# A change to a kernel

A Trainium2 kernel in raw Bass. Each change is traced through the code before it is run; then its result is given, and at the end why.

## The inputs

From the reference program:

~~~python
D_MODEL = 1024
BATCH = 1
SEQ = 4096
DEPTH = 1
N_MIXERS = 2
GRID_W = 64
N_FOURIER_GROUPS = 4
FOURIER_GROUP_DIM = D_MODEL // N_FOURIER_GROUPS
N_HEADS = 16
HEAD_DIM = D_MODEL // N_HEADS
WIN_ROWS = 8
WIN_COLS = 16
N_EXPERTS = 32
N_GROUPS = 4
EXPERTS_PER_GROUP = N_EXPERTS // N_GROUPS
TOP_K = 2
D_EXPERT = D_MODEL // 2
ROUTE_BLOCK = 256
DEEPNORM_ALPHA = (2 * DEPTH) ** 0.25
DEEPNORM_BETA = (8 * DEPTH) ** -0.25
LN_EPS = 1e-5
N_FOURIER_LAYERS = (DEPTH + N_MIXERS - 1) // N_MIXERS
N_NA_LAYERS = DEPTH // N_MIXERS
kernel_name = 'hybrid_fnet_natten_grouped_moe_deepnorm'
_drawn_inputs = setup_inputs
def setup_inputs(seed: int = 0) -> dict:
    key = jax.random.key(seed)
    ks = jax.random.split(key, 14)
    f32 = jnp.float32
    def nrm(k, shape, scale):
        return jax.random.normal(k, shape, f32) * scale
    d_inv = D_MODEL ** -0.5
    return {
        'x': nrm(ks[0], (BATCH, SEQ, D_MODEL), 1.0),
        'fourier_w_in': nrm(ks[1], (N_FOURIER_LAYERS, D_MODEL, D_MODEL), d_inv),
        'fourier_w_out': nrm(ks[2], (N_FOURIER_LAYERS, D_MODEL, D_MODEL), d_inv * DEEPNORM_BETA),
        'na_w_qkv': nrm(ks[3], (N_NA_LAYERS, D_MODEL, 3 * D_MODEL), d_inv),
        'na_rpb': nrm(ks[4], (N_NA_LAYERS, N_HEADS, 2 * WIN_ROWS - 1, 2 * WIN_COLS - 1), 0.02),
        'na_w_out': nrm(ks[5], (N_NA_LAYERS, D_MODEL, D_MODEL), d_inv * DEEPNORM_BETA),
        'router_w': nrm(ks[6], (D_MODEL, N_EXPERTS), d_inv),
        'router_b': nrm(ks[7], (N_EXPERTS,), 0.01),
        'expert_w_gate': nrm(ks[8], (DEPTH, N_EXPERTS, D_MODEL, D_EXPERT), d_inv),
        'expert_w_up': nrm(ks[9], (DEPTH, N_EXPERTS, D_MODEL, D_EXPERT), d_inv),
        'expert_w_down': nrm(ks[10], (DEPTH, N_EXPERTS, D_EXPERT, D_MODEL), D_EXPERT ** -0.5 * DEEPNORM_BETA),
        'ln_g': 1.0 + nrm(ks[11], (DEPTH, 2, D_MODEL), 0.02),
        'ln_b': nrm(ks[12], (DEPTH, 2, D_MODEL), 0.02),
    }
def setup_inputs(seed=0):
    import zlib
    import numpy as np
    out = dict(_drawn_inputs(seed))
    spreads = {}
    factors = {}
    for name, (base, spread) in spreads.items():
        noise = np.random.default_rng([zlib.crc32(name.encode()), seed]).standard_normal(out[name].shape)
        drawn = base * np.exp(spread * noise) if base else spread * noise
        out[name] = __import__('jax').numpy.asarray(drawn.astype(out[name].dtype))
    for name, factor in factors.items():
        out[name] = (out[name] * factor).astype(out[name].dtype)
    return out
~~~

## The kernel

This version passes the check below. Parts that the changes do not touch are left out, as marked.

~~~python
from contextlib import ExitStack
import numpy as np
import concourse.bass as bass
from concourse import mybir
P = 128
S, D = 4096, 1024
N2 = S // P
GROUP_DIM = 256
NG = D // GROUP_DIM
CH = D // P
HALF = 512
E, EG, EPG = 32, 4, 8
F = 512
FC = F // P
PAIRS = P // 2
# ... lines 16 to 21 stand in the diff
FB = 4
ARENA = 16512
ALPHA = 2.0 ** 0.25
EPS = 1e-5
F32 = mybir.dt.float32
F32R = mybir.dt.float32r
I32 = mybir.dt.int32
# ... lines 29 to 31 left out
ds = bass.ds
def shape_constants():
# ... lines 34 to 70 left out
    before = (np.arange(P)[:, None] < np.arange(P)[None, :]) * 1.0
# ... lines 72 to 78 left out
    at, cols, off = {}, [], 0
    for name, a in parts:
        a = a.reshape(P, -1)
        at[name] = (off, off + a.shape[1])
# ... lines 83 to 86 left out
def own_wait(eng, sem, value, gate):
    eng.wait_ge(sem, value)
    eng.sem_inc(gate, 1)
PASSES = ((0, 0), (0, 1), (1, 0))
class Steps:
    def __init__(self, eng, sem):
        self.eng, self.sem, self.start, self.k = eng, sem, 0, 0
    def begin(self, start):
        self.start, self.k = start, 0
    def link(self, ins):
        self.k += 1
        ins.then_inc(self.sem, 1)
        self.eng.wait_ge(self.sem, self.start + self.k)
# ... lines 100 to 103 left out
def is_first(g, n=1):
    return isinstance(g, int) and g < n
# ... lines 106 to 109 left out
def tr_base(g):
    if isinstance(g, int) and g >= GROUPS - 1:
        return 8 * g if g == GROUPS - 1 else 8 * (GROUPS - 1) + 4
    return 8 * g + 4
def bcast(v, n):
    return bass.AP(v.tensor, v.offset, [[0, n]] + [list(d) for d in v.ap])
def rep_mid(v, n):
    return bass.AP(v.tensor, v.offset, [list(v.ap[0]), [0, n]] + [list(d) for d in v.ap[1:]])
def rep_last(v, n):
    return bass.AP(v.tensor, v.offset, [list(d) for d in v.ap] + [[0, n]])
def trunk_kernel(nc, x, w_in, w_out, router_w, router_b, w_gate, w_up, w_down, ln_g, ln_b,
# ... lines 121 to 128 stand in the diff
            return t[:, :]
        class Row:
            def __init__(self, kib, end):
                self.byte, self.end = int(kib * 1024), int(end * 1024)
            def take(self, name, cols, dt=F32):
                self.byte, lo = self.byte + (cols * 4 + 31) // 32 * 32, self.byte
                assert self.byte <= self.end, name
                return at(name, lo / 1024, cols, dt)
        def sem(name):
            return ctx.enter_context(nc.semaphore(name))
        A = [at("a_hi", 0, CH * D, F32R), at("a_lo", 32, CH * D, F32R)]
        B = [at("b_hi", 64, CH * D, F32R), at("b_lo", 96, CH * D, F32R)]
# ... lines 141 to 157 left out
        cmp = at("cmp", 176, D)[0:1, :].rearrange("p (e j) -> p e j", e=E)
        grow = Row(192, 200)
        rw, m2s = grow.take("rw", CH * E), grow.take("m2s", 2 * 2 * P)
        wgu = [[at(f"wgu{b}_{n}", kib, 2 * CH * F, F32R).rearrange("p (m c f) -> p m c f", m=2, c=CH)
                for n, kib in (("hi", lo), ("lo", lo + 32))] for b, lo in enumerate((0, 128))]
        wd = [at(f"wd_{n}", kib, FC * D, F32R).rearrange("p (c f) -> p c f", c=FC)
              for n, kib in (("hi", 64), ("lo", 80))]
        mxT = [at(f"mxT_{n}", kib, D, F32R).rearrange("p (c n) -> p c n", c=CH)
               for n, kib in (("hi", 96), ("lo", 100))]
        hidT = [at(f"hidT_{n}", kib, F, F32R).rearrange("p (c n) -> p c n", c=FC)
                for n, kib in (("hi", 104), ("lo", 106))]
# ... lines 169 to 194 stand in the diff
                return v.rearrange("p (a b) -> p a b", a=dims[0])
            if len(dims) == 3:
                return v.rearrange("p (a b c) -> p a b c", a=dims[0], b=dims[1])
            return v
        lnst, lnmv = small("lnst", FB, 2, 6), small("lnmv", FB, 2)
        lnstd, lnrs, lnsh = small("lnstd", FB), small("lnrs", FB), small("lnsh", FB)
        sc, sel, sel2, eq, rank, msum = (small(n, 2, E) for n in ("sc", "sel", "sel2", "eq", "rank", "msum"))
        onehot = [small("onehot0", 2, E), small("onehot1", 2, E)]
        top = [small("top0", 2, EG), small("top1", 2, EG)]
# ... lines 204 to 209 stand in the diff
            return cst[:, lo:hi]
        f1, ident, before, ones = (cview(n) for n in ("f1", "ident", "before", "ones"))
        first, firstg, ebase, steps = (cview(n) for n in ("first", "firstg", "ebase", "steps"))
# ... lines 213 to 220 stand in the diff
        w_out_s = w_out_t.rearrange("p (c n) -> p c n", c=CH)
        fold = fold_t.rearrange("p (m c g n) -> p m c g n", m=2, c=CH, g=NG)
        foldq = fold_t.rearrange("p (m q n) -> p m q n", m=2, n=P)
# ... lines 224 to 230 left out
        rows = rows_t.rearrange("p (b s d) -> p b s d", b=2, s=2)
        hT = hT_t.rearrange("p (c n) -> p c n", c=CH)
        xrow_s = xrow.rearrange("p (d c) -> p c d", c=CH)
        pairs = [ctx.enter_context(nc.psum_tensor(f"ps{i}", [P, D], F32)) for i in range(4)]
        bank = [pairs[i // 2][:, (i % 2) * HALF:(i % 2 + 1) * HALF] for i in range(8)]
        psP, psQ, psX, psR = pairs
        psG, psY, psX0, psX1 = bank[0], pairs[1], bank[4], bank[5]
        psU = bank[1][:, 0:F // 2], bank[7][:, 0:F // 2]
        psH = bank[6][:, 0:2 * P], bank[0][:, 0:2 * P]
        c_in = sem("c_in")
        rb_in = sem("rb_in")
        wo_in, wi_in = sem("wo_in"), sem("wi_in")
        folded_e, folded_o = sem("folded_e"), sem("folded_o")
        x_in = [sem("x_in0"), sem("x_in1")]
        y1_out = [sem("y1_out0"), sem("y1_out1")]
        job_ps, job_act, job_dve = sem("job_ps"), sem("job_act"), sem("job_dve")
        yt_in = [sem("yt_in0"), sem("yt_in1")]
        rows_in = [sem("rows_in0"), sem("rows_in1")]
        xj_ps, xj_ev = sem("xj_ps"), sem("xj_ev")
        q_ps, p_ps, q_ev, p_ev, q_used = (sem(n) for n in ("q_ps", "p_ps", "q_ev", "p_ev", "q_used"))
# ... lines 251 to 258 stand in the diff
        dve_gate, pool_gate = sem("dve_gate"), sem("pool_gate")
        edge_ok, edge_read, edge_zero = sem("edge_ok"), sem("edge_read"), sem("edge_zero")
        tab_ok = sem("tab_ok")
# ... lines 262 to 268 stand in the diff
            sem(n) for n in ("silu_ok", "hida_ok", "hidb_ok", "h0_ps", "h1_ps", "hh_ev", "hl_ev"))
# ... lines 270 to 277 stand in the diff
        JOB_AB = JOB_S1 + 2 * N2
        AB_JOBS = 4 * CH
        def phase0_dst(j):
            h = slice(j % 2 * HALF, (j % 2 + 1) * HALF)
# ... lines 282 to 287 left out
        def ab_dst(j, part):
            return (A, B)[j // 16][part][:, j % 16 // 2, j % 2 * HALF:(j % 2 + 1) * HALF]
        def s2_src(jj):
            return psX[:, (jj % 2) * HALF:(jj % 2 + 1) * HALF].rearrange(
                "p (c q m n) -> p c q m n", c=2, q=2, m=2)
        def s2_dst(part, m, jj):
            return xt[part][:, m, 2 * jj:2 * jj + 2, :].rearrange("p c (q n) -> p c q n", q=2)
# ... lines 295 to 300 stand in the diff
                hi = eng.value_load(tstart[0:1, ds(2 * i + b + 1, 1)], min_val=2, max_val=MAX_TILES)
                tile(lo, 2 * i + b, b, lo, 0, last)
                tile(lo + 1, 2 * i + b, b, lo, 1, last)
                with eng.If(hi > lo + 2):
                    with eng.Fori(lo + 2, hi) as t:
                        tile(t, 2 * i + b, b, lo, 2, last)
            with eng.Fori(0, E // 2 - 1) as i:
                for b in range(2):
                    expert(i, b)
            expert(E // 2 - 1, 0)
            expert(E // 2 - 1, 1, last=True)
        block = ctx.enter_context(nc.Block())
        @block.sync
        def _(sp):
            for b in range(2):
                sp.sem_inc(y1_out[b], 16)
            sp.dma_start(cst[:, :], consts).then_inc(c_in, 16)
            sp.dma_start(w_out_s, w_out.rearrange("(c p) n -> p c n", p=P)).then_inc(wo_in, 16)
            sp.dma_start(w_in_s, w_in.rearrange("(c p) n -> p c n", p=P)).then_inc(wi_in, 16)
            x_v = x.rearrange("(p n) d -> p n d", n=N2)
            def load_x(i, b):
                sp.dma_start(xch[:, b], x_v[:, ds(4 * i + 2 * b, 2), :]).then_inc(x_in[b], 16)
            load_x(0, 0)
            load_x(0, 1)
# ... lines 325 to 333 stand in the diff
                sp.dma_start(yd[:, ds(4 * i + 2 * b, 2), :], ych[:, b]).then_inc(y1_out[b], 16)
            STEPS = N2 // 4
            with sp.Fori(0, STEPS - 1) as i:
                for b in range(2):
                    sp.wait_ge(job_ps, JOB_S1 + 8 * i + 4 * b + 4)
# ... lines 339 to 342 left out
            for b in range(2):
                sp.wait_ge(y1_out[b], 16 * STEPS + 16)
            def load_yt(g, i, b, first=False):
                if not first:
                    sp.wait_ge(xj_ps, s2_base(g - 2) + 4)
                sp.dma_start(yt[:, b], yd_v[:, ds(2 * g, 2), :]).then_inc(yt_in[b], 16)
                sp.dma_start(m2t[:, b], m2[:, ds(2 * g, 2), :]).then_inc(yt_in[b], 16)
            yd_v = yd.rearrange("(q a) n d -> (a n) q d", a=4)
# ... lines 351 to 357 stand in the diff
            sp.dma_start(rwv, router_w.rearrange("(c p) e -> p c e", p=P)).then_inc(rb_in, 16)
            sp.dma_start(lng[:, :], bcast(ln_g[0], P)).then_inc(ln_in, 16)
            sp.dma_start(lnb[:, :], bcast(ln_b[0], P)).then_inc(ln_in, 16)
# ... lines 361 to 363 left out
            with sp.Fori(1, GROUPS // 2 - 1) as i:
# ... lines 365 to 367 left out
            for b in range(2):
                store_h(GROUPS - 2 + b, b)
# ... lines 370 to 397 stand in the diff
                for b in range(FB):
                    load_fin(FB * i + b, i, b)
        @block.tensor
        def _(pe):
# ... lines 402 to 478 left out
            def second_stage(g, i, b):
                base_j = s2_base(g)
                pe.wait_ge(yt_in[b], 32 * i + 32)
                for jj in range(4):
# ... lines 483 to 488 left out
                    for c in range(2):
                        for q in range(2):
                            lo = (jj % 2) * HALF + c * 256 + q * P
# ... lines 492 to 496 left out
            def product(g, m, ps, w, free, done, edge_row=False):
# ... lines 498 to 511 left out
                mm.then_inc(done, 1)
            def turn_rows(g, b, base_j):
                for s in range(2):
                    pe.wait_ge(h_ok, 2 * g + 1 + s)
                    for hh in range(2):
# ... lines 517 to 520 left out
                        for c in range(4):
                            lo = (jj % 2) * HALF + c * P
# ... lines 523 to 527 left out
                    if s == 0 and not is_first(g):
                        pe.wait_ge(sg_ok, g)
# ... lines 530 to 532 left out
                    mm.then_inc(lg_ps, 1)
            def ranks(g):
                pe.wait_ge(m_ok, g + 1)
# ... lines 536 to 540 left out
                nc.tensor.matmul(r2, ones, msum[:, 1], start=False, stop=True).then_inc(rk_ps, 1)
# ... lines 542 to 566 left out
            pe.sem_inc(x1_ps, 1)
            pe.sem_inc(y1_ps, 1)
            pe.wait_ge(p_ev, GROUPS)
            pe.wait_ge(q_ev, GROUPS)
            pe.wait_ge(xj_ev, tr_base(GROUPS) + 4)
            pe.wait_ge(tab_ok, 1)
            def turn_x(half, done):
# ... lines 574 to 577 left out
                mm.then_inc(done, 1)
            def turn_hidden(half, done):
# ... lines 580 to 582 left out
                mm.then_inc(done, 1)
# ... lines 584 to 590 left out
            def tile(t, e, b, lo, kind, last):
# ... lines 592 to 600 left out
                pe.wait_ge(xrow_in, 16 * t + 32)
                turn_x(0, x0_ps)
                pe.wait_ge(hidb_ok, t + 1)
                turn_hidden(1, h1_ps)
                turn_x(1, x1_ps)
                pe.wait_ge(wlo_ok, PIECES * e + PIECES)
                pe.wait_ge(ya_ok, t + 1)
                pe.wait_ge(yd_ok, t + 1)
                for h in range(2):
                    cols = slice(h * HALF, (h + 1) * HALF)
                    for n, (l, r) in enumerate(PASSES):
                        if h == 0 and n != 1:
                            pe.wait_ge(hh_ev if n == 0 else hl_ev, 2 * t + 2)
                        for c in range(FC):
                            mm = nc.tensor.matmul(psY[:, cols], hidT[l][:, c, :],
# ... lines 616 to 619 left out
            pe.wait_ge(xrow_in, 16)
            turn_x(0, x0_ps)
            turn_x(1, x1_ps)
            expert_tiles(pe, tile)
        @block.scalar
        def _(act):
            def empty(dst, src, j):
                act.wait_ge(job_ps, j + 1)
                nc.scalar.copy(dst, src).then_inc(job_act, 1)
# ... lines 629 to 642 left out
            for j in range(AB_JOBS):
                act.wait_ge(ab_ps, j + 1)
                nc.scalar.copy(ab_dst(j, 0), bank[j % 8]).then_inc(ab_hi, 1)
# ... lines 646 to 651 left out
            def empty_turn(base_j, g):
                for jj in range(4):
                    act.wait_ge(xj_ps, base_j + jj + 1)
                    if jj == 2 or (jj == 0 and not is_first(g)):
                        act.wait_ge(lg_ps, 2 * g + jj // 2)
                    hh = jj % 2
                    nc.scalar.copy(hT[:, 4 * hh:4 * hh + 4, :].rearrange("p c n -> p (c n)"),
                                   psX[:, (jj % 2) * HALF:(jj % 2 + 1) * HALF]).then_inc(xj_ev, 1)
            def scores(g):
                act.wait_ge(lg_ps, 2 * g + 2)
                if not is_first(g):
                    act.wait_ge(dest_ok, g)
                nc.scalar.activation(sc.rearrange("p s e -> p (s e)"), psR[:, 0:2 * E],
                                     ACT.Sigmoid).then_inc(sg_ok, 1)
            def group(g, b, last=False):
# ... lines 667 to 669 left out
                nc.scalar.copy(qs, psQ[:, :]).then_inc(q_ev, 1)
# ... lines 671 to 676 left out
                nc.scalar.activation(lnstd[:, 0:2], lnmv[:, 0:2, 1], ACT.Sqrt, bias=eps_c).then_inc(std_ok, 1)
                act.wait_ge(nrm_ok, g + 1)
                for s in range(2):
                    nc.scalar.activation(rows[:, b, s, :], rows[:, b, s, :], ACT.Identity,
                                         bias=lnsh[:, s:s + 1], scale=lnrs[:, s:s + 1]
# ... lines 682 to 685 left out
            nc.scalar.copy(edge[0][:, :, 0], xt[0][:, 1, :, 0].bitcast(F32)).then_inc(edge_read, 1)
            act.wait_ge(edge_read, 1)
            act.wait_ge(xl_ev, 4)
            nc.scalar.copy(xt[0][:, 1, :, 0], zer[:, 0:CH]).then_inc(edge_ok, 1)
# ... lines 690 to 698 left out
            def split(e, j, dst):
                act.wait_ge(wraw_in[j % SLOTS], 16 * (PIECES // SLOTS * e + j // SLOTS + 1))
                nc.scalar.copy(dst, wraw[:, j % SLOTS, :]).then_inc(whi_ok, 1)
# ... lines 702 to 704 left out
            def turn_x(t):
                for half, ps, done in ((0, psX0, x0_ps), (1, psX1, x1_ps)):
                    act.wait_ge(done, t + 1 + half)
                    nc.scalar.copy(mxT[0][:, 4 * half:4 * half + 4, :].rearrange("p c n -> p (c n)"),
                                   ps).then_inc(xh_ev, 1)
            def tile(t, e, b, lo, kind, last):
                if kind == 0:
                    act.wait_ge(y1_ps, lo + 1)
# ... lines 713 to 716 left out
                if kind < 2 and not last:
                    split_gu(e + 1, 1 - b, range(4 * kind, 4 * kind + 2))
                for half, done in ((0, h0_ps), (1, h1_ps)):
                    act.wait_ge(done, t + 1)
                    nc.scalar.copy(hidT[0][:, 2 * half:2 * half + 2, :].rearrange("p c n -> p (c n)"),
                                   psH[half]).then_inc(hh_ev, 1)
                turn_x(t + 1)
# ... lines 724 to 769 stand in the diff
            dve.wait_ge(wi_in, 16)
            nc.vector.tensor_tensor(foldq[:, 0, :, 1:P], w_in_g[:, :, 1:P],
                                    w_in_g[:, :, GROUP_DIM - 1:P:-1], ALU.add).then_inc(folded_e, 1)
# ... lines 773 to 812 left out
            def rows_ready(g, b, i):
# ... lines 814 to 830 left out
                nc.vector.scalar_tensor_tensor(lnsh[:, 0:2], lnmv[:, 0:2, 0], -1.0, lnrs[:, 0:2],
                                               ALU.mult, ALU.mult).then_inc(nrm_ok, 1)
                for s in range(2):
                    dve.wait_ge(hn_ok, 2 * g + s + 1)
                    nc.vector.tensor_tensor(rows[:, b, s, :], rows[:, b, s, :], lng[:, :],
                                            ALU.mult).then_inc(hg_ok, 1)
# ... lines 837 to 840 left out
            def choose(g):
                dve.wait_ge(sg_ok, g + 1)
# ... lines 843 to 857 left out
                link(nc.vector.tensor_reduce(gmax, gsum, AX, ALU.max))
                link(nc.vector.tensor_tensor(geq, gsum, rep_last(gmax, EG), ALU.is_equal))
                link(nc.vector.tensor_tensor(geq, geq, rep_mid(firstg, 2), ALU.mult))
                link(nc.vector.tensor_reduce(gmax, geq, AX, ALU.max))
                link(nc.vector.tensor_tensor(geq, rep_mid(firstg, 2), rep_last(gmax, EG), ALU.is_equal))
                for k in range(2):
                    link(nc.vector.tensor_tensor(grp(onehot[k]), grp(onehot[k]), rep_last(geq, EPG),
                                                 ALU.mult))
                nc.vector.tensor_tensor(msum, onehot[0], onehot[1], ALU.add).then_inc(m_ok, 1)
            def place(g):
                for k in range(2):
# ... lines 869 to 876 stand in the diff
                    rep_mid(base[:, :], 2), ALU.add))
                link(nc.vector.tensor_tensor(base[:, :], base[:, :],
                                             psR[:, HALF + 2 * E:HALF + 3 * E], ALU.add))
                link(nc.vector.tensor_tensor(rank, rank, rep_mid(ebase, 2), ALU.add))
                for k in range(2):
# ... lines 882 to 892 stand in the diff
                    choose(g - 2)
                    place(g - 2)
                    assert step.k == ROUTE_STEPS, step.k
                if not (isinstance(g, int) and g == GROUPS - 1):
                    empty_s2(g + 1)
                rows_ready(g, b, i)
                if not is_first(g, 2):
                    assert step.k == ROUTE_STEPS + ROWS_STEPS
# ... lines 901 to 926 left out
            nc.vector.tensor_copy(tstart[0:1, :], cum[0:1, :]).then_inc(tab_ok, 1)
# ... lines 928 to 935 left out
            def turn_x(t):
                for half, ps in ((0, psX0), (1, psX1)):
                    hi, lo = (mxT[n][:, 4 * half:4 * half + 4, :].rearrange("p c n -> p (c n)")
                              for n in range(2))
                    dve.wait_ge(xh_ev, 2 * t + half + 1)
                    nc.vector.tensor_tensor(lo, ps, hi.bitcast(F32), ALU.subtract).then_inc(xlo_ev, 1)
            def tile(t, e, b, lo_t, kind, last):
# ... lines 943 to 947 left out
                for half, done, ok in ((0, ua_ps, hida_ok), (1, ub_ps, hidb_ok)):
                    cols = slice(half * F // 2, (half + 1) * F // 2)
                    dve.wait_ge(done, t + 1)
                    if half == 0:
                        dve.wait_ge(silu_ok, t + 1)
                    nc.vector.tensor_tensor(hid[:, cols], sgate[:, cols], psU[half],
                                            ALU.mult).then_inc(ok, 1)
                for half in range(2):
                    hi, lo = (hidT[n][:, 2 * half:2 * half + 2, :].rearrange("p c n -> p (c n)")
                              for n in range(2))
                    dve.wait_ge(hh_ev, 2 * t + half + 1)
                    nc.vector.tensor_tensor(lo, psH[half],
                                            hi.bitcast(F32), ALU.subtract).then_inc(hl_ev, 1)
                turn_x(t + 1)
# ... lines 962 to 969 stand in the diff
            dve.wait_ge(ln2_in, 32)
            def invert(t, b):
                dve.wait_ge(fstd_ok, t + 1)
# ... lines 973 to 1017 stand in the diff
                                    w_in_g[:, :, GROUP_DIM - 1:P:-1], ALU.subtract).then_inc(folded_o, 1)
# ... lines 1019 to 1025 stand in the diff
                for s in range(2):
                    pool.indirect_dma_start(
                        rows[:, b, s, :], None, x,
                        bass.IndirectOffsetOnAxis(ap=rowg[:, 2 * b + s:2 * b + s + 1], axis=0)
                    ).then_inc(rows_in[b], 16)
# ... lines 1031 to 1038 stand in the diff
                        pool.indirect_dma_start(
                            lists, bass.IndirectOffsetOnAxis(ap=desti[:, 2 * s + k:2 * s + k + 1], axis=0),
                            payg[:, 4 * s + 2 * k:4 * s + 2 * k + 2], None).then_inc(list_out, 16)
            def shift(g, b):
                for s in range(2):
                    pool.wait_ge(hg_ok, 2 * g + s + 1)
                    nc.gpsimd.tensor_tensor(rows[:, b, s, :], rows[:, b, s, :], lnb[:, :],
                                            ALU.add).then_inc(h_ok, 1)
            def group(g, b, i):
                fetch(g, i, b)
                if not is_first(g, 2):
# ... lines 1050 to 1059 stand in the diff
                for b in range(2):
                    group(2 * i + b, b, i)
            for b in range(2):
# ... lines 1063 to 1103 stand in the diff
                nc.gpsimd.tensor_tensor(fin_r[:, b, :], fin_r[:, b, :], lnb2,
                                        ALU.add).then_inc(fh_ok, 1)
                if not is_first(i):
                    own_wait(pool, fin_out[b], 16 * i, pool_gate)
                nc.gpsimd.tensor_copy(rowg[:, b:b + 1], rowix[:, ds(t, 1)]).then_inc(rowg_ok, 1)
                pool.wait_ge(fh_ok, t + 1)
                own_wait(pool, rowg_ok, GROUPS + t + 1, pool_gate)
                pool.indirect_dma_start(
                    out, bass.IndirectOffsetOnAxis(ap=rowg[:, b:b + 1], axis=0),
                    fin_r[:, b, :], None).then_inc(fin_out[b], 16)
            for b in range(FB):
# ... lines 1115 to 1118 left out
            for b in range(FB):
                pool.wait_ge(fin_out[b], 16 * (TILES // FB))
# ... lines 1121 to 1143 left out
~~~

## The check

Each version is built for the chip and then run in the instruction-level simulator with its race detector on. The run must end, and the outputs must be finite and agree with the reference within bounds. A version can fail by a data race, a semaphore race, a deadlock, NaN or inf, wrong values, a read of memory that it has not written, or a refusal by the build. The simulator fills memory that was never written with NaN and refuses most reads of bytes that still belong to an earlier tile.

## Change 1, to the kernel above

~~~diff
--- before.py
+++ after.py
@@ -16,6 +16,9 @@
 GROUPS = PAIRS // 4
 TILES = S // P
 RANKS = S
+BLOCKS = RANKS // P
+LANE_BITS = P.bit_length() - 1
+ENTRY_BITS = (E * BLOCKS).bit_length() - 1
 MAX_TILES = 2 * TILES + 2 * E
 SLOTS = 4
 PIECES, GU_PIECES = 12, 8
@@ -121,8 +124,8 @@
                  consts, const_at, m2, row_of, out):
     yd = nc.dram_tensor("first_stage", [P, N2, D], F32).ap()
     hd = nc.dram_tensor("h_rows", [S, D], F32).ap()
-    lists = nc.dram_tensor("expert_lists", [E * RANKS, 2], I32).ap()
-    ye = nc.dram_tensor("expert_out", [2 * S + P, D], F32).ap()
+    lists = nc.dram_tensor("expert_lists", [P * E * BLOCKS, 2], I32).ap()
+    acc = nc.dram_tensor("sums", [S + P, D], F32).ap()
     with ExitStack() as ctx:
         def at(name, kib, cols, dt=F32):
             t = nc.alloc_sbuf_tensor_at(name, [P, cols], dt, offset=ARENA + int(kib * 1024))
@@ -169,26 +172,26 @@
         xrow = at("xrow", 108, D)
         wraw = at("wraw", 112, SLOTS * D).rearrange("p (s d) -> p s d", s=SLOTS)
         yrow, sgate, hid = at("yrow", 192, D), at("sgate", 196, F), at("hid", 198, F)
-        fin_y = at("fin_y", 0, FB * 2 * D).rearrange("p (b k d) -> p b k d", b=FB, k=2)
         fin_r = at("fin_r", 128, FB * D).rearrange("p (b d) -> p b d", b=FB)
         lng2, lnb2 = at("lng2", 160, D), at("lnb2", 164, D)
         keep = Row(200, 207.8)
         cst = keep.take("cst", consts.shape[1])
         rowix = keep.take("rowix", TILES, I32)
-        pay = keep.take("pay", TILES * 2 * 2, I32)
-        gates = keep.take("gates", TILES * 2)
+        pay = keep.take("pay", TILES, I32)
         base = keep.take("base", E)
         tstart = keep.take("tstart", E + 1, I32)
         desti = keep.take("desti", 4, I32)
         payg = keep.take("payg", 8, I32)
+        entry_t = keep.take("entries", 2 * 2 * BLOCKS, I32)
         rowg = keep.take("rowg", FB, I32)
-        ix = keep.take("ix", 2, I32)
+        ixg = keep.take("ixg", 1, I32)
         sx = keep.take("sx", 1, I32)
-        eps_c = keep.take("eps_c", 1)
+        sxn = keep.take("sxn", 1, I32)
+        eps_c, eps2_c = keep.take("eps_c", 1), keep.take("eps2_c", 1)
         zer = keep.take("zer", E)
         rb = keep.take("rb", E)
         mid = keep.take("mid", CH * NG)
-        padl = keep.take("padl", 2 * P, I32)
+        padl = keep.take("padl", 2 * BLOCKS, I32)
         def small(name, *dims):
             v = (keep if name.startswith("ln") else grow).take(name, int(np.prod(dims)))
             if len(dims) == 2:
@@ -204,6 +207,7 @@
         kmax, gsum, geq = (small(n, 2, EG) for n in ("kmax", "gsum", "geq"))
         gmax, gden = small("gmax", 2), small("gden", 2)
         gk, destf = small("gk", 2, 2), small("destf", 2, 2)
+        dint, dlane = grow.take("dint", 4, I32), grow.take("dlane", 4, I32)
         ntile, cum = small("ntile", E), small("cum", E + 1)
         def cview(name):
             lo, hi = const_at[name]
@@ -213,8 +217,8 @@
         cs = cview("cs").rearrange("p (m k n) -> p m k n", m=2, k=2)
         alt = cview("alt").rearrange("p (g n) -> p g n", g=NG)
         m2t = m2s[:, :].rearrange("p (b q n) -> p b q n", b=2, q=2)
-        payv = pay[:, :].rearrange("p (t k w) -> p t k w", t=TILES, k=2)
-        gatev = gates[:, :].rearrange("p (t k) -> p t k", t=TILES)
+        paygv = payg[:, :].rearrange("p (s k w) -> p s k w", s=2, k=2)
+        entries = entry_t.rearrange("p (b r w) -> p b r w", b=2, w=2)
         rwv = rw.rearrange("p (c e) -> p c e", c=CH)
         w_in_s = w_in_t.rearrange("p (c n) -> p c n", c=CH)
         w_in_g = w_in_t.rearrange("p (q n) -> p q n", n=GROUP_DIM)
@@ -251,8 +255,8 @@
         var_ok, std_ok, nrm_ok, hn_ok, hg_ok, h_ok = (
             sem(n) for n in ("var_ok", "std_ok", "nrm_ok", "hn_ok", "hg_ok", "h_ok"))
         h_out = [sem("h_out0"), sem("h_out1")]
-        lg_ps, sg_ok, m_ok, rk_ps, dest_ok, list_out = (
-            sem(n) for n in ("lg_ps", "sg_ok", "m_ok", "rk_ps", "dest_ok", "list_out"))
+        lg_ps, sg_ok, m_ok, rk_ps, gate_ok, dest_ok, list_out = (
+            sem(n) for n in ("lg_ps", "sg_ok", "m_ok", "rk_ps", "gate_ok", "dest_ok", "list_out"))
         pad_made, pad_out, pay_made = sem("pad_made"), sem("pad_out"), sem("pay_made")
         ln_in, rowg_ok, payg_ok, made = (sem(n) for n in ("ln_in", "rowg_ok", "payg_ok", "made"))
         dve_step = sem("dve_step")
@@ -262,7 +266,8 @@
         ab_ps, ab_hi, ab_lo, xl_ev = sem("ab_ps"), sem("ab_hi"), sem("ab_lo"), sem("xl_ev")
         wraw_in = [sem(f"wraw_in{n}") for n in range(SLOTS)]
         whi_ok, wlo_ok = sem("whi_ok"), sem("wlo_ok")
-        ix_in, xrow_in, y_out, sx_ok = sem("ix_in"), sem("xrow_in"), sem("y_out"), sem("sx_ok")
+        entries_in, spare_out = [sem("entries_in0"), sem("entries_in1")], sem("spare_out")
+        xrow_in, y_out, ixg_ok, sx_ok = sem("xrow_in"), sem("y_out"), sem("ixg_ok"), sem("sx_ok")
         g_ps, ua_ps, ub_ps, x0_ps, x1_ps, xh_ev, xlo_ev = (
             sem(n) for n in ("g_ps", "ua_ps", "ub_ps", "x0_ps", "x1_ps", "xh_ev", "xlo_ev"))
         silu_ok, hida_ok, hidb_ok, h0_ps, h1_ps, hh_ev, hl_ev = (
@@ -270,8 +275,8 @@
         y0_ps, y1_ps, ya_ok, yd_ok = (sem(n) for n in ("y0_ps", "y1_ps", "ya_ok", "yd_ok"))
         ln2_in = sem("ln2_in")
         fin_in = [sem(f"fin_in{b}") for b in range(FB)]
-        fa_ok, fs_ok, fstd_ok, fn_ok, fnn_ok, fg_ok, fb_ok, fh_ok = (
-            sem(n) for n in ("fa_ok", "fs_ok", "fstd_ok", "fn_ok", "fnn_ok", "fg_ok", "fb_ok", "fh_ok"))
+        fstd_ok, fn_ok, fnn_ok, fg_ok, fb_ok, fh_ok = (
+            sem(n) for n in ("fstd_ok", "fn_ok", "fnn_ok", "fg_ok", "fb_ok", "fh_ok"))
         fin_out = [sem(f"fin_out{b}") for b in range(FB)]
         JOB_TR = 18
         JOB_S1 = JOB_TR + 18
@@ -295,6 +300,13 @@
         def gu_piece(b, part, j):
             w = wgu[b][part][:, j // 4]
             return w[:, 2 * (j % 4):2 * (j % 4) + 2, :].rearrange("p c f -> p (c f)")
+        def block_of(t, lo):
+            return (t - lo).with_bounds(min_val=0, max_val=BLOCKS - 1) if t is not lo else 0
+        def gate_of(t, b, lo):
+            return entries[:, b, ds(block_of(t, lo), 1), 1].bitcast(F32)
+        def entries_there(eng, e, b, kind):
+            if kind == 0:
+                eng.wait_ge(entries_in[b], 8 * e + 16 - 8 * b)
         def expert_tiles(eng, tile):
             def expert(i, b, last=False):
                 lo = eng.value_load(tstart[0:1, ds(2 * i + b, 1)], min_val=0, max_val=MAX_TILES)
@@ -325,9 +337,9 @@
             sp.dma_start(rowix[:, :], row_of).then_inc(c_in, 16)
             sp.dma_start(rb[:, :], bcast(router_b, P)).then_inc(rb_in, 16)
             sp.wait_ge(pad_made, 1)
-            pads = lists.rearrange("(b p r) w -> b p (r w)", p=P, r=P)
-            for b in range(E * RANKS // (P * P)):
-                sp.dma_start(pads[b], padl).then_inc(pad_out, 16)
+            sp.dma_start(lists.rearrange("(p e r) w -> p e (r w)", p=P, e=E),
+                         bass.AP(padl.tensor, padl.offset,
+                                 [list(padl.ap[0]), [0, E], [1, 2 * BLOCKS]])).then_inc(pad_out, 16)
             def store_y(i, b):
                 sp.wait_ge(job_act, jobs_even(JOB_S1 + 4 * b + 3) + 4 * i)
                 sp.wait_ge(job_dve, jobs_odd(JOB_S1 + 4 * b + 3) + 4 * i)
@@ -351,7 +363,9 @@
             def store_h(g, b):
                 sp.wait_ge(h_ok, 2 * g + 2)
                 sp.dma_start(hd_v[:, ds(2 * g, 2), :], rows[:, b]).then_inc(h_out[b], 16)
+                sp.dma_start(acc_v[:, ds(2 * g, 2), :], rows[:, b]).then_inc(h_out[b], 16)
             hd_v = hd.rearrange("(t p) d -> p t d", p=P)
+            acc_v = acc[0:S, :].rearrange("(t p) d -> p t d", p=P)
             sp.wait_ge(ab_ps, AB_JOBS)
             load_yt(0, 0, 0, first=True)
             load_yt(1, 0, 1, first=True)
@@ -370,28 +384,40 @@
             wg_v = w_gate.rearrange("e (p h c) f -> p e h (c f)", p=P, h=4)
             wu_v = w_up.rearrange("e (p h c) f -> p e h (c f)", p=P, h=4)
             wd_v = w_down.rearrange("e (c p) f -> p e c f", p=P)
-            def load_expert(e):
+            lists_v = lists.rearrange("(p e r) w -> p e (r w)", p=P, e=E)
+            def load_entries(e, b):
+                sp.dma_start(entry_t[:, b * 2 * BLOCKS:(b + 1) * 2 * BLOCKS].rearrange(
+                    "p (o w) -> p o w", o=1), lists_v[:, ds(e, 1), :]).then_inc(entries_in[b], 16)
+            def load_expert(e, b):
                 for j in range(PIECES):
                     if not is_first(e) or j >= SLOTS:
                         sp.wait_ge(wlo_ok, PIECES * e + j - SLOTS + 1)
                     w, h = (wg_v, wu_v, wd_v)[j // 4], j % 4
                     sp.dma_start(wraw[:, j % SLOTS:j % SLOTS + 1, :], w[:, ds(e, 1), h, :]
                                  ).then_inc(wraw_in[j % SLOTS], 16)
+                    if j == 4 and not is_first(e, 2):
+                        done = sp.value_load(tstart[0:1, ds(e - 1, 1)], min_val=2, max_val=MAX_TILES)
+                        sp.wait_ge(ya_ok, done + 2)
+                        sp.wait_ge(yd_ok, done + 2)
+                        load_entries(e, b)
             sp.wait_ge(p_ps, GROUPS)
-            load_expert(0)
-            with sp.Fori(1, E) as e:
-                load_expert(e)
+            load_expert(0, 0)
+            sp.wait_ge(list_out, 64 * GROUPS)
+            load_entries(0, 0)
+            load_entries(1, 1)
             sp.wait_ge(tab_ok, 1)
+            load_expert(1, 1)
+            with sp.Fori(1, E // 2) as i:
+                for b in range(2):
+                    load_expert(2 * i + b, b)
             total = sp.value_load(tstart[0:1, E:E + 1], min_val=2 * E, max_val=MAX_TILES)
-            sp.wait_ge(y_out, total * 16 + 16)
+            sp.wait_ge(y_out, total * 16 + 32)
             sp.dma_start(lng2, bcast(ln_g[1], P)).then_inc(ln2_in, 16)
             sp.dma_start(lnb2, bcast(ln_b[1], P)).then_inc(ln2_in, 16)
-            ye_v = ye[0:2 * S, :].rearrange("(t p k) d -> p t k d", p=P, k=2)
             def load_fin(t, i, b):
                 if not is_first(i):
                     sp.wait_ge(fin_out[b], 16 * i)
-                sp.dma_start(fin_r[:, b:b + 1, :], hd_v[:, ds(t, 1), :]).then_inc(fin_in[b], 16)
-                sp.dma_start(fin_y[:, b:b + 1], ye_v[:, ds(t, 1)]).then_inc(fin_in[b], 16)
+                sp.dma_start(fin_r[:, b:b + 1, :], acc_v[:, ds(t, 1), :]).then_inc(fin_in[b], 16)
             for b in range(FB):
                 load_fin(b, 0, b)
             with sp.Fori(1, TILES // FB) as i:
@@ -724,46 +750,32 @@
                 if kind < 2 and not last:
                     split_gu(e + 1, 1 - b, range(4 * kind + 2, 4 * kind + 4))
                 act.wait_ge(y0_ps, t + 1)
-                act.wait_ge(y_out, 16 * t + 16)
-                nc.scalar.copy(yrow[:, 0:HALF], psY[:, 0:HALF]).then_inc(ya_ok, 1)
+                entries_there(act, e, b, kind)
+                act.wait_ge(y_out, 16 * t + 32)
+                nc.scalar.mul(yrow[:, 0:HALF], psY[:, 0:HALF], gate_of(t, b, lo)).then_inc(ya_ok, 1)
             act.wait_ge(p_ps, GROUPS)
             split_gu(0, 0, range(GU_PIECES))
             act.wait_ge(tab_ok, 1)
             turn_x(0)
             expert_tiles(act, tile)
-            def scale(t, i, b):
-                act.wait_ge(fin_in[b], 32 * i + 32)
-                nc.scalar.mul(fin_r[:, b, :], fin_r[:, b, :], ALPHA).then_inc(fa_ok, 1)
             def deviation(t, b):
                 act.wait_ge(fn_ok, t + 1)
                 nc.scalar.activation(lnstd[:, b:b + 1], lnmv[:, b, 1:2], ACT.Sqrt,
-                                     bias=eps_c).then_inc(fstd_ok, 1)
+                                     bias=eps2_c).then_inc(fstd_ok, 1)
             def normalize(t, b):
                 act.wait_ge(fnn_ok, t + 1)
                 nc.scalar.activation(fin_r[:, b, :], fin_r[:, b, :], ACT.Identity,
                                      bias=lnsh[:, b:b + 1], scale=lnrs[:, b:b + 1]).then_inc(fg_ok, 1)
-            def fin(t, i, b):
-                if not is_first(t):
-                    deviation(t - 1, (b - 1) % FB)
-                if not is_first(TILES - 1 - t if isinstance(t, int) else t):
-                    scale(t + 1, i if b < FB - 1 else i + 1, (b + 1) % FB)
-                if not is_first(t):
-                    normalize(t - 1, (b - 1) % FB)
-            scale(0, 0, 0)
-            for b in range(FB):
-                fin(b, 0, b)
-            with act.Fori(1, TILES // FB - 1) as i:
+            with act.Fori(0, TILES // FB) as i:
                 for b in range(FB):
-                    fin(FB * i + b, i, b)
-            for b in range(FB):
-                fin(TILES - FB + b, TILES // FB - 1, b)
-            deviation(TILES - 1, FB - 1)
-            normalize(TILES - 1, FB - 1)
+                    deviation(FB * i + b, b)
+                    normalize(FB * i + b, b)
         @block.vector
         def _(dve):
             step = Steps(dve, dve_step)
             link = step.link
             nc.vector.memset(eps_c, EPS)
+            nc.vector.memset(eps2_c, EPS / ALPHA ** 2)
             nc.vector.memset(base[:, :], 0.0)
             nc.vector.memset(zer, 0.0).then_inc(made, 1)
             dve.wait_ge(c_in, 32)
@@ -869,8 +881,12 @@
                     link(nc.vector.tensor_tensor(eq, sc, onehot[k], ALU.mult))
                     link(nc.vector.tensor_reduce(gk[:, :, k], eq, AX, ALU.add))
                 link(nc.vector.tensor_tensor(gden, gk[:, :, 0], gk[:, :, 1], ALU.add))
+                link(nc.vector.tensor_scalar(gden, gden, ALPHA, None, ALU.mult))
                 link(nc.vector.reciprocal(gden, gden))
-                nc.vector.tensor_tensor(gatev[:, ds(2 * g, 2), :], gk, rep_last(gden, 2), ALU.mult)
+                if not is_first(g):
+                    dve.wait_ge(list_out, 64 * g)
+                nc.vector.tensor_tensor(paygv[:, :, :, 1].bitcast(F32), gk, rep_last(gden, 2),
+                                        ALU.mult).then_inc(gate_ok, 1)
                 dve.wait_ge(rk_ps, g + 1)
                 link(nc.vector.tensor_tensor(
                     rank, psR[:, HALF:HALF + 2 * E].rearrange("p (s e) -> p s e", s=2),
@@ -882,11 +898,13 @@
                     link(nc.vector.tensor_tensor(eq, rank, onehot[k], ALU.mult))
                     link(nc.vector.tensor_reduce(
                         destf[:, :, k], eq, AX, ALU.add))
-                if not is_first(g):
-                    dve.wait_ge(list_out, 64 * g)
-                nc.vector.tensor_copy(desti[:, :], destf.rearrange("p s k -> p (s k)")).then_inc(dest_ok, 1)
+                link(nc.vector.tensor_copy(dint, destf.rearrange("p s k -> p (s k)")))
+                link(nc.vector.tensor_scalar(dlane, dint, P - 1, ENTRY_BITS, ALU.bitwise_and,
+                                             ALU.logical_shift_left))
+                link(nc.vector.tensor_scalar(dint, dint, LANE_BITS, None, ALU.logical_shift_right))
+                nc.vector.tensor_tensor(desti[:, :], dint, dlane, ALU.bitwise_or).then_inc(dest_ok, 1)
                 dve.wait_ge(dest_ok, g + 1)
-            ROWS_STEPS, ROUTE_STEPS = 3, 33
+            ROWS_STEPS, ROUTE_STEPS = 3, 37
             def group(g, b, i):
                 if not is_first(g, 2):
                     step.begin(2 * ROWS_STEPS + (ROUTE_STEPS + ROWS_STEPS) * (g - 2))
@@ -962,8 +980,10 @@
                 if kind < 2 and not last:
                     split_gu(e + 1, 1 - b, range(4 * kind + 2, 4 * kind + 4))
                 dve.wait_ge(y1_ps, t + 2)
-                dve.wait_ge(y_out, 16 * t + 16)
-                nc.vector.tensor_copy(yrow[:, HALF:D], psY[:, HALF:D]).then_inc(yd_ok, 1)
+                entries_there(dve, e, b, kind)
+                dve.wait_ge(y_out, 16 * t + 32)
+                nc.vector.tensor_scalar(yrow[:, HALF:D], psY[:, HALF:D], gate_of(t, b, lo_t), None,
+                                        ALU.mult).then_inc(yd_ok, 1)
             split_gu(0, 0, range(GU_PIECES))
             turn_x(0)
             expert_tiles(dve, tile)
@@ -973,45 +993,33 @@
                 link(nc.vector.reciprocal(lnrs[:, b:b + 1], lnstd[:, b:b + 1]))
                 nc.vector.scalar_tensor_tensor(lnsh[:, b:b + 1], lnmv[:, b, 0:1], -1.0,
                                                lnrs[:, b:b + 1], ALU.mult, ALU.mult).then_inc(fnn_ok, 1)
-            def add_experts(t, b):
-                dve.wait_ge(fa_ok, t + 1)
-                for k in range(2):
-                    a = nc.vector.scalar_tensor_tensor(fin_r[:, b, :], fin_y[:, b, k, :],
-                                                       gates[:, ds(2 * t + k, 1)], fin_r[:, b, :],
-                                                       ALU.mult, ALU.add)
-                    if k == 0:
-                        link(a)
-                a.then_inc(fs_ok, 1)
-                dve.wait_ge(fs_ok, t + 1)
+            def normal(t, i, b):
+                dve.wait_ge(fin_in[b], 16 * i + 16)
                 statistics(fin_r[:, b, :], b).then_inc(fn_ok, 1)
             def gain(t, b):
                 dve.wait_ge(fg_ok, t + 1)
                 nc.vector.tensor_tensor(fin_r[:, b, :], fin_r[:, b, :], lng2,
                                         ALU.mult).then_inc(fb_ok, 1)
-            def fin(t, b):
-                step.begin(start + 3 * t - 1 if not is_first(t) else start)
+            def fin(t, i, b):
+                step.begin(start + 2 * t if is_first(t) else start + 2 * t - 1)
+                normal(t, i, b)
                 if not is_first(t):
                     invert(t - 1, (b - 1) % FB)
-                add_experts(t, b)
-                if not is_first(t):
                     gain(t - 1, (b - 1) % FB)
             start = step.start + step.k
             for b in range(FB):
-                fin(b, b)
+                fin(b, 0, b)
             with dve.Fori(1, TILES // FB) as i:
                 for b in range(FB):
-                    fin(FB * i + b, b)
-            step.begin(start + 3 * TILES - 1)
+                    fin(FB * i + b, i, b)
+            step.begin(start + 2 * TILES - 1)
             invert(TILES - 1, FB - 1)
             gain(TILES - 1, FB - 1)
         @block.gpsimd
         def _(pool):
-            nc.gpsimd.iota(padl.rearrange("p (r w) -> p r w", w=2), [[1, P], [2 * S, 2]], base=0,
-                           channel_multiplier=0).then_inc(pad_made, 1)
-            nc.gpsimd.iota(payv[:, :, :, 0], [[P, TILES], [0, 2]], base=0,
-                           channel_multiplier=1).then_inc(pay_made, 1)
-            nc.gpsimd.iota(payv[:, :, :, 1], [[2 * P, TILES], [1, 2]], base=0,
-                           channel_multiplier=2).then_inc(pay_made, 1)
+            nc.gpsimd.iota(padl.rearrange("p (r w) -> p r w", w=2), [[0, BLOCKS], [0, 2]], base=S,
+                           channel_multiplier=1).then_inc(pad_made, 1)
+            nc.gpsimd.iota(pay[:, :], [[P, TILES]], base=0, channel_multiplier=1).then_inc(pay_made, 1)
             pool.wait_ge(wi_in, 16)
             nc.gpsimd.memset(foldq[:, 1, :, 0:1], 0.0).then_inc(folded_o, 1)
             nc.gpsimd.tensor_tensor(foldq[:, 1, :, 1:P], w_in_g[:, :, 1:P],
@@ -1019,7 +1027,7 @@
             def fetch(g, i, b):
                 if not is_first(g, 2):
                     pool.wait_ge(xj_ps, tr_base(g - 1) + 4)
-                    pool.wait_ge(h_out[b], 16 * i)
+                    pool.wait_ge(h_out[b], 32 * i)
                 nc.gpsimd.tensor_copy(rowg[:, 2 * b:2 * b + 2], rowix[:, ds(2 * g, 2)]
                                       ).then_inc(rowg_ok, 1)
                 own_wait(pool, rowg_ok, g + 1, pool_gate)
@@ -1031,8 +1039,10 @@
             def list_tokens(g):
                 if not is_first(g):
                     pool.wait_ge(list_out, 64 * g)
-                nc.gpsimd.tensor_copy(payg[:, :], pay[:, ds(8 * g, 8)]).then_inc(payg_ok, 1)
+                nc.gpsimd.tensor_copy(paygv[:, :, :, 0], rep_last(pay[:, ds(2 * g, 2)], 2)
+                                      ).then_inc(payg_ok, 1)
                 pool.wait_ge(payg_ok, g + 1)
+                pool.wait_ge(gate_ok, g + 1)
                 own_wait(pool, dest_ok, g + 1, pool_gate)
                 for s in range(2):
                     for k in range(2):
@@ -1050,10 +1060,10 @@
                     list_tokens(g - 2)
                 shift(g, b)
             pool.wait_ge(c_in, 32)
-            pool.wait_ge(pay_made, 2)
+            pool.wait_ge(pay_made, 1)
             pool.wait_ge(ab_ps, AB_JOBS)
             pool.wait_ge(ln_in, 32)
-            pool.wait_ge(pad_out, 16 * (E * RANKS // (P * P)))
+            pool.wait_ge(pad_out, 16)
             group(0, 0, 0)
             group(1, 1, 0)
             with pool.Fori(1, GROUPS // 2 - 1) as i:
@@ -1063,41 +1073,47 @@
                 group(GROUPS - 2 + b, b, GROUPS // 2 - 1)
             list_tokens(GROUPS - 2)
             list_tokens(GROUPS - 1)
-            lists_v = lists.rearrange("(r p) w -> r p w", p=P)
             pool.wait_ge(p_ps, GROUPS)
-            pool.wait_ge(list_out, 64 * GROUPS)
             for b in range(2):
-                pool.wait_ge(h_out[b], 16 * (GROUPS // 2))
+                pool.wait_ge(h_out[b], 32 * (GROUPS // 2))
             pool.wait_ge(tab_ok, 1)
-            nc.gpsimd.memset(yrow[:, 0:HALF], 0.0).then_inc(ya_ok, 1)
-            nc.gpsimd.memset(yrow[:, HALF:D], 0.0).then_inc(yd_ok, 1)
-            nc.gpsimd.iota(sx[:, :], [[0, 1]], base=2 * S, channel_multiplier=1).then_inc(sx_ok, 1)
-            pool.wait_ge(sx_ok, 1)
+            nc.gpsimd.iota(sx[:, :], [[0, 1]], base=S, channel_multiplier=1).then_inc(sx_ok, 1)
+            nc.gpsimd.iota(sxn[:, :], [[0, 1]], base=S, channel_multiplier=1).then_inc(sx_ok, 1)
+            nc.gpsimd.memset(yrow[:, :], 0.0).then_inc(ya_ok, 2)
+            pool.wait_ge(ya_ok, 2)
+            pool.dma_start(acc[S:S + P, :], yrow[:, :]).then_inc(spare_out, 16)
+            pool.wait_ge(spare_out, 16)
             def gather(t):
                 own_wait(pool, x1_ps, t + 1, pool_gate)
-                pool.indirect_dma_start(xrow, None, hd, bass.IndirectOffsetOnAxis(ap=ix[:, 0:1], axis=0)
+                pool.indirect_dma_start(xrow, None, hd, bass.IndirectOffsetOnAxis(ap=ixg[:, 0:1], axis=0)
                                         ).then_inc(xrow_in, 16)
             def scatter(t):
                 pool.wait_ge(ya_ok, t + 1)
                 own_wait(pool, yd_ok, t + 1, pool_gate)
-                pool.indirect_dma_start(ye, bass.IndirectOffsetOnAxis(ap=sx[:, 0:1], axis=0),
-                                        yrow, None).then_inc(y_out, 16)
-                pool.wait_ge(y_out, 16 * t + 16)
+                pool.wait_ge(sx_ok, 2)
+                pool.indirect_dma_start(acc, bass.IndirectOffsetOnAxis(ap=sx[:, 0:1], axis=0),
+                                        yrow, None, compute_op=ALU.add).then_inc(y_out, 16)
+                own_wait(pool, y_out, 16 * t + 16, pool_gate)
+                nc.gpsimd.tensor_copy(sx[:, :], sxn[:, :]).then_inc(sx_ok, 1)
+                own_wait(pool, sx_ok, 2 * t + 3, pool_gate)
             def tile(t, e, b, lo, kind, last):
-                r = (e * (RANKS // P) + (t - lo)).with_bounds(
-                    min_val=0, max_val=E * RANKS // P - 1)
-                pool.dma_start(ix[:, :].rearrange("p (o w) -> p o w", o=1),
-                               lists_v[ds(r, 1)].rearrange("o p w -> p o w")).then_inc(ix_in, 16)
-                pool.wait_ge(ix_in, 16 * t + 16)
+                entries_there(pool, e, b, kind)
+                own_wait(pool, x1_ps, t + 1, pool_gate)
+                nc.gpsimd.tensor_copy(ixg[:, :], entries[:, b, ds(block_of(t, lo), 1), 0]
+                                      ).then_inc(ixg_ok, 1)
+                own_wait(pool, ixg_ok, t + 1, pool_gate)
                 gather(t)
                 scatter(t)
-                own_wait(pool, xrow_in, 16 * t + 16, pool_gate)
-                nc.gpsimd.tensor_copy(sx[:, :], ix[:, 1:2]).then_inc(sx_ok, 1)
-                own_wait(pool, sx_ok, t + 2, pool_gate)
+                nc.gpsimd.tensor_copy(sxn[:, :], ixg[:, :]).then_inc(sx_ok, 1)
+                own_wait(pool, sx_ok, 2 * t + 4, pool_gate)
             expert_tiles(pool, tile)
             total = pool.value_load(tstart[0:1, E:E + 1], min_val=2 * E, max_val=MAX_TILES)
             gather(total)
             scatter(total)
+            pool.wait_ge(ya_ok, total + 2)
+            own_wait(pool, yd_ok, total + 2, pool_gate)
+            pool.indirect_dma_start(acc, bass.IndirectOffsetOnAxis(ap=sx[:, 0:1], axis=0),
+                                    yrow, None, compute_op=ALU.add).then_inc(y_out, 16)
             pool.wait_ge(ln2_in, 32)
             def fin(t, i, b):
                 pool.wait_ge(fb_ok, t + 1)
~~~

### Trace

**1. Hunks in order.**
- Constants: BLOCKS=32, LANE_BITS=7, ENTRY_BITS=10.
- DRAM: `lists` becomes lane-major, `ye` is replaced by `acc` [4224, 1024].
- SBUF: `fin_y`, `gates`, `ix` go. `pay` and `padl` shrink. `entry_t`, `ixg`, `sxn`, `eps2_c`, `dint`, `dlane` are new.
- Semaphores: `gate_ok`, `entries_in[2]`, `spare_out`, `ixg_ok` are new. `fa_ok`, `fs_ok`, `ix_in` go.
- Helpers: `block_of`, `gate_of`, `entries_there`.
- SP: one pad DMA, a second store of `rows` into `acc`, prefetch of entries, one final load.
- Scalar and Vector: the y evacuation multiplies by a gate and waits for `y_out` 16t+32. The final phase loses the combine.
- Vector routing: gates go into `payg`, the list index is computed in integers, ROUTE_STEPS is 37.
- Pool: iotas, `list_tokens`, the zeroing of `yrow`, accumulating scatter, one extra scatter at the end.

**2. Space.** `pay` was 512 B, `gates` 256, `padl` 1024, `ix` 32, together 1824. The new `pay` is 128, `entries` 512, `padl` 256, and `ixg`, `sxn`, `eps2_c` 32 each, together 992. The `keep` row shrinks. The `grow` row gains 64 B, which is small.

**3. List index.** An old destination e*4096+r gives `dint >> 7` = 32e + r//128, below 1024, and `dlane` = (r & 127) << 10. Their OR is lane*1024 + 32e + block, matching `"(p e r) w -> p e (r w)"` with e=32, r=32. The float source is below 2^17, hence exact. Shifts and AND are raw-bit operations, exact by the Trainium skill's DVE scalar-operand page. Each added operation is linked, and the last ends with `dve.wait_ge(dest_ok, g + 1)`.

**4. Step count.** Does 37 hold? Added links are one scaling of `gden`, the copy into `dint`, the AND/shift, and the right shift: four. 33+4=37, so the assert agrees. In the final phase the first trip has no link and each later trip has one link in `invert` plus one possible in hidden lines: `step.begin(start + 2 * t - 1)`. The body of `statistics` and the head of `invert` are left out, so this count cannot be completed here; the replaced form was 3t-1 with one link in `add_experts` removed, which agrees with 2t-1.

**5. Reuse of `payg` and `desti`.** Vector writes the gates after `dve.wait_ge(list_out, 64 * g)`, when all four scatters of each earlier group have landed (4×16). The `desti` write comes later on the same engine, so the wait removed there is covered. Pool writes word 0 behind its own `list_out` wait, and the scatters wait for `payg_ok`, `gate_ok` and `dest_ok`. This place is ordered.

**6. Rows and pads.** `store_h` now issues two DMAs, each +16 on `h_out[b]`. `fetch` waits 32*i, and the end waits 32*(GROUPS//2). The pad DMA is one +16 against `pool.wait_ge(pad_out, 16)`. Pad rows are S+p, inside the 4224 rows of `acc`; the gather of `hd` at such rows relies on bounds, unlike for the earlier pads, whose token word was 0..127. The new `padl` writes S+p in both words (`[[0, BLOCKS], [0, 2]], base=S`), and the gather reads `hd` with `ixg` = S+p.
Is that out of bounds? `hd` is `[S, D]`, so index 4096+p names a row past its end. The indirect call passes no printed bound. What such a call does with a row past the end is not stated by the Trainium skill, and the builder's default is not shown. This stays an open suspicion, met only when a padded tile is gathered.

**7. Entry loads.** `entries_there` waits 8e+16-8b; with e=2i+b this is 16i+16, one DMA per use of the slot. Refill for e waits for `ya_ok` and `yd_ok` at done+2, with done = tstart[e-1]. If each counter starts from 2 and gains one per tile, done+2 means that every tile below done has been evacuated. The scheme therefore needs a starting credit of 2 on both counters.

**8. Scatter pipeline.** Scalar tile t waits `y_out` 16t+32, so scatters 0 to t+1 must be complete. Scatter(t) waits `ya_ok >= t+1` and `yd_ok >= t+1`. With credit 2, scatter(0) and scatter(1) need no evacuated tile and write zeros. Scatter(2) writes tile 0. The last scatter waits total+2 on both. Again credit 2 is needed on both.

**9. Who gives the credit?** The removed lines were `memset(yrow[:, 0:HALF], 0.0).then_inc(ya_ok, 1)` and `memset(yrow[:, HALF:D], 0.0).then_inc(yd_ok, 1)`. The added line is `nc.gpsimd.memset(yrow[:, :], 0.0).then_inc(ya_ok, 2)`. It covers `ya_ok` with 2. No added line gives `yd_ok` anything. The only other printed increment of `yd_ok` is Vector's evacuation at the end of each tile.
Could an unprinted line supply it? The earlier version needed exactly one starting count: its scatter(t) read tile t-1 after `yd_ok >= t+1`. Its memset supplied that one, and unprinted lines are unchanged.

**10. Tile 0 by hand.**
- `ya_ok`=2, `yd_ok`=0.
- TensorE reaches `pe.wait_ge(ya_ok, 1)`, which passes, then `pe.wait_ge(yd_ok, 1)`, which blocks. The `psY` matmuls follow that wait.
- Scalar waits `y0_ps >= 1`, which counts TensorE's y matmuls.
- Vector waits `y1_ps >= 2`. `pe.sem_inc(y1_ps, 1)` supplied the first; the second is for tile 0's y matmuls.
- Vector also waits `y_out >= 32`. Pool finishes gather(0) and in scatter(0) waits `own_wait(pool, yd_ok, 1, ...)`, so `y_out` stays 0.
- Vector's first `yd_ok` increment lies behind both waits.

TensorE waits for Vector, Vector waits for TensorE and for Pool, and Pool waits for Vector. No timing breaks this cycle.

**11. Would the `psY` reuse also have raced?** With credit 2, `ya_ok >= t+1` only shows tile t-2 evacuated. Before its first y matmul TensorE also waits `hh_ev >= 2t+2`, and Scalar raises that after tile t-1's y copy in its strict FIFO. The second half follows `hl_ev >= 2t+2`, likewise behind Vector's y copy. So that suspicion closes.

**12. Accumulating DMAs.** `own_wait(pool, y_out, 16 * t + 16, ...)` stands after each scatter, so two accumulates do not overlap until the final one, which follows scatter(total) and its wait. Tokens within one tile are distinct, as one expert lists a token once. These scatters are never reached.

**13. Weighing.** Gather(0) uses expert 0's first block and may contain a pad row only if the expert has under 128 tokens; with 8192 assignments over 32 experts the mean is 256, so a short first block is less likely, while an out-of-range gather would come in later tiles. The missing `yd_ok` credit stops tile 0 on every schedule and comes first. The forecast is a deadlock at the first expert tile, with TensorE, Vector and Pool held on `yd_ok`.

Verdict before the run: it deadlocks (chance of passing: 4 in 100).

### Result

The version deadlocked.

~~~text
DeadlockException: Deadlock detected!
simulate(): machine quiescent with 27 timeline(s) still parked — deadlock:
  core 0 I-2340: parked on SemWait { wait: SyncWait { sync_type: semaphore, id: 166, ant_name: Some("xrow_in"), wait_mode: sem_ge_reg, wait_value: None, wait_reg: Some("PE_tmp_2337") }, receive_overhead_ns: 29 }
  core 0 I-347: parked on SemWait { wait: SyncWait { sync_type: semaphore, id: 162, ant_name: Some("wlo_ok"), wait_mode: sem_ge_imm, wait_value: Some(15), wait_reg: None }, receive_overhead_ns: 0 }
  core 0 I-4414: parked on SemWait { wait: SyncWait { sync_type: semaphore, id: 181, ant_name: Some("h1_ps"), wait_mode: sem_ge_reg, wait_value: None, wait_reg: Some("Activation_tmp_4382") }, receive_overhead_ns: 8 }
[cut]
~~~

## Trying a fix

Steps 9 and 10 found it: `yd_ok` lacks its credit of 2. In the cut message TensorE waits on `xrow_in`, earlier than step 10 placed it, because Pool's `scatter(0)` blocks gather(1); `h1_ps` and `wlo_ok` 15 follow. Step 6's out-of-range `hd` gather is mended too.

~~~diff
--- before.py
+++ after.py
@@ -124,5 +124,5 @@
                  consts, const_at, m2, row_of, out):
     yd = nc.dram_tensor("first_stage", [P, N2, D], F32).ap()
-    hd = nc.dram_tensor("h_rows", [S, D], F32).ap()
+    hd = nc.dram_tensor("h_rows", [S + P, D], F32).ap()
     lists = nc.dram_tensor("expert_lists", [P * E * BLOCKS, 2], I32).ap()
     acc = nc.dram_tensor("sums", [S + P, D], F32).ap()
@@ -1082,6 +1082,8 @@
             nc.gpsimd.memset(yrow[:, :], 0.0).then_inc(ya_ok, 2)
             pool.wait_ge(ya_ok, 2)
+            pool.sem_inc(yd_ok, 2)
             pool.dma_start(acc[S:S + P, :], yrow[:, :]).then_inc(spare_out, 16)
-            pool.wait_ge(spare_out, 16)
+            pool.dma_start(hd[S:S + P, :], yrow[:, :]).then_inc(spare_out, 16)
+            pool.wait_ge(spare_out, 32)
             def gather(t):
                 own_wait(pool, x1_ps, t + 1, pool_gate)
~~~

After the memset has completed, `yd_ok` starts at 2, so scatters 0 and 1 add zeros and scatter(t) then writes tile t-2; `y_out` ends at 16*total+32, as SP expects. Pad rows now gather zeros from `hd` rows S+p. The remaining risk is a race that the deadlock hid, most likely at `psY`, where TensorE's own `yd_ok` wait now counts one tile less and `hl_ev` must carry the order. A pass is likely. Chance of passing: 77 in 100.

The patched version passed the check.

The run confirms that the cycle is gone, in the simulator and not on a chip. The patch cures the fault: `pool.sem_inc(yd_ok, 2)` stands behind the wait for the whole memset, and nothing of the change is given up. The `hd` hunk ran only together with that line, so it is not proven alone. No race was reported at `psY`, whose `t + 1` waits stayed.

## Why change 1 failed

A wait whose first missing increment depends on that same wait never passes. Pool's wait for `yd_ok` 1 in `scatter(0)` is such a wait; this is read from the code, as the cut message does not print it. Before the change, the second memset raised `yd_ok` by 1, all that a pipeline one tile shallower needed. The Trainium skill's hang page names unsatisfiable semaphore waits as a hang cause, so a chip would hang too.

The trace in hindsight. The forecast of a deadlock was right. Step 9 decided it: no added line credits `yd_ok`.

Step 10 is false in "then `pe.wait_ge(yd_ok, 1)`, which blocks": TensorE stops earlier, at `xrow_in`, and does not reach `pe.wait_ge(ya_ok, 1)` either. "Vector waits `y1_ps >= 2`" is false too: Vector stops before that, at the latest at its wait for `hh_ev` 2, held by Scalar. "Scalar waits `y0_ps >= 1`" fails in the same way: Scalar stops at `h1_ps`. So "TensorE waits for Vector" is false as well: TensorE waits for Pool's gather(1). "Vector waits for TensorE and for Pool" holds only through Scalar, since Vector does not reach its `y_out` wait either. Step 13 repeats the first error in "TensorE, Vector and Pool held on `yd_ok`"; only Pool is.

The runs bear out the missing credit. Step 6's doubt, what a gather of `hd` rows from 4096 on does, is not settled: the patched version gives `hd` S + P rows and zeroes the spare ones, so no such gather ran past the end. Step 11's `t + 1` waits with credit 2 did run in the patched version, and no race was reported. Step 4's count rested partly on left-out lines, and its "the first trip has no link" is false: `start + 2 * t - 1` at t = 1 needs one link from trip 0, which must stand in the left-out `statistics`, the only part of that trip that is not printed. That step is also false in saying that the head of `invert` is left out: it is printed.

To carry over. When a pipeline gets deeper and its starting credits are rewritten, list every semaphore that the pipeline's stages wait on and check that each gets the credit that its first waits need; merging two memsets that each raised a different semaphore can drop one.
